# A change to a kernel

A Trainium2 kernel in raw Bass. Each change is traced through the code before it is run; then its result is given, and at the end why.

## The inputs

From the reference program:

~~~python
D_MODEL = 1024
BATCH = 1
SEQ = 512
DEPTH = 2
DEC_BATCH = 8
DEC_SEQ = 1
PAST_LEN = 4096
PAGE_SIZE = 128
N_EVEN = (DEPTH + 1) // 2
N_ODD = DEPTH // 2
D_A = D_MODEL // 2
D_B = D_MODEL // 2
N_HEADS = 8
HEAD_DIM = D_A // N_HEADS
N_KV_HEADS = 2
Q_PER_KV = N_HEADS // N_KV_HEADS
IDX_HEADS = 8
IDX_DIM = 64
TOPK_MAX = 256
Q_BLOCK = 128
N_BUCKETS = 32
REL_MAX_EXACT = N_BUCKETS // 2
REL_MAX_DIST = 128
RG_BLOCKS = 8
RG_BLOCK = D_B // RG_BLOCKS
RG_CONV = 4
RG_C = 8.0
D_C = D_MODEL
CHUNK = 128
C_GROUPS = 8
C_GROUP_DIM = D_C // C_GROUPS
D_FF = 256 * ((8 * D_MODEL // 3 + 255) // 256)
FFN_CONV = 3
EPS = 1e-6
AB_SPLITS = (N_HEADS * HEAD_DIM, N_KV_HEADS * HEAD_DIM, N_KV_HEADS * HEAD_DIM,
             IDX_HEADS * IDX_DIM, IDX_DIM, IDX_HEADS, D_B, D_B)
P_AB = sum(AB_SPLITS)
kernel_name = 'hybrid_dsa_rglru_gmlp_step'
~~~

The reference program's inputs, by name, type and shape:

~~~text
x_prompt: float32 [1, 512, 1024]
x_sample: float32 [8, 1, 1024]
cache_k: float32 [1, 320, 128, 2, 64]
cache_v: float32 [1, 320, 128, 2, 64]
cache_idx_k: float32 [1, 320, 128, 64]
state_rglru_h: float32 [1, 8, 512]
state_rglru_conv: float32 [1, 8, 3, 512]
state_ffn_conv: float32 [2, 8, 2, 2816]
page_table: int32 [8, 32]
norm_mix: float32 [2, 1024]
norm_ffn: float32 [2, 1024]
norm_final: float32 [1024]
rel_bias: float32 [32, 8]
w_in_ab: float32 [1, 1024, 2376]
w_out_ab: float32 [1, 1024, 1024]
rg_conv_w: float32 [1, 4, 512]
rg_conv_b: float32 [1, 512]
rg_wa: float32 [1, 8, 64, 64]
rg_ba: float32 [1, 512]
rg_wx: float32 [1, 8, 64, 64]
rg_bx: float32 [1, 512]
rg_lambda: float32 [1, 512]
w_in_c: float32 [1, 1024, 2048]
b_in_c: float32 [1, 2048]
sgu_norm: float32 [1, 1024]
sgu_w: float32 [1, 8, 128, 128]
sgu_b: float32 [1, 8, 128]
w_out_c: float32 [1, 1024, 1024]
ffn_w_up: float32 [2, 1024, 5632]
ffn_conv_w: float32 [2, 3, 2816]
ffn_conv_b: float32 [2, 2816]
ffn_w_down: float32 [2, 2816, 1024]
~~~

## The kernel

This version passes the check below. Parts that the changes do not touch are left out, as marked.

~~~python
import math
from contextlib import ExitStack
import numpy as np
import concourse.bass as bass
from concourse import mybir
ACT = mybir.ActivationFunctionType
ALU = mybir.AluOpType
AX = mybir.AxisListType
F32 = mybir.dt.float32
F32R = mybir.dt.float32r
BF16 = mybir.dt.bfloat16
I32 = mybir.dt.int32
P = 128
# ... lines 14 to 36 left out
NK = 2 * P + 1
NP = NK + 5
BIG = 1e30
OUT, GONE = -3.0e38, -3.4e38
# ... lines 41 to 44 left out
    at, out = 0, {}
# ... lines 46 to 67 left out
def build_step(nc, ins, outs):
    (wstream, x_t, vec, rg_w, h0, conv0, ffn0, pages, page2, cache_kv, cache_i, rel, rel4, sgu_w, sgu_b,
     sgu_w0, sgu_b0, c_ident, c_dist, c_blocks, c_pick, c_slots) = ins
    y_o, k_o, v_o, ki_o, h_o, c_o, cv_o, f_o = outs
    with ExitStack() as ctx:
        sem = lambda name: ctx.enter_context(nc.semaphore(name))
        base = 16512
        limit = nc.sbuf_usable_end
        def at(name, shape, dt, offset):
            size = int(np.prod(shape[1:])) * (2 if dt == BF16 else 4)
            assert offset % 32 == 0 and offset + size <= limit, (name, offset, size, limit)
            return nc.alloc_sbuf_tensor_at(name, shape, dt, offset=offset)
# ... lines 80 to 114 left out
        o_relu = o
# ... lines 116 to 121 left out
        o_wi = o
# ... lines 123 to 134 left out
        pp = at("pp", [P, 2, NK], F32, o); o += 2112
# ... lines 136 to 143 left out
        assert o <= o_tmp, (o, o_tmp)
        dist = at("dist", [32, 640], F32, o_gg)
        fneg = at("fneg", [8, 640], F32, o_gg + 2560)
        relt = at("relt", [32, 8], F32, o_gg + 5632)
        blocks = at("blocks", [P, 2, P], F32, o_gg + 5696)
        rr, ii, th = (at(n, [P, 4, T], F32, o_xn + 8320 * i) for i, n in enumerate(("rr", "ii", "th")))
        xc = at("xc", [P, 4, T], F32, o_tmp + 8192)
        q1 = at("q1", [P, 4, T], F32, o_xr)
        wax = at("wax", [P, 2, 4, P], F32, o_qi)
        ikt = [at(f"ikt{i}", [P, 4, P], F32, o_tmp + 2048 * i) for i in range(4)]
        kv = at("kv", [P, 4, 4, 2 * P], F32, o_ik)
        mrow = at("mrow", [P, DEC * 8], F32, o_relu + 7232)
        kst = at("kst", [P, DEC, 2 * P], F32, o_whl + SLAB * 4)
        o = o_whl + 3 * SLAB * 4
        qpad = at("qpad", [P, DEC * P + P], F32, o)
        dge = at("dge", [P, 16, 33], F32, o + 4608)
        pts = at("pts", [P, 4, P], F32, o + 4608)
        slots = at("slots", [P, 2 * P], F32, o + 6720)
        hot_b = at("hot_b", [P, 16, 32], F32, o_qi)
        hott = at("hott", [P, 2, NK], F32, o_qi + 2048)
        pickb = [at(f"pickb{n}", [P, P * (n + 1)], BF16, o_qi + 4128 + P * n * (n + 1)) for n in range(NCH)]
        identb = at("identb", [P, P], BF16, o_qi + 4128 + P * 20)
        o = o_tmp
        i1 = at("i1", [P, NK], I32, o)
        eq = at("eq", [P, NK], F32, o); o += 1056
        i2 = at("i2", [P, NK], I32, o)
        pre = at("pre", [P, NK], F32, o); o += 1056
        hi_k = at("hi_k", [P, NK], F32, o)
        diag = at("diag", [P, 2, P], F32, o)
        gt = at("gt", [P, NK], F32, o); o += 1056
        lo_k = at("lo_k", [P, NK], F32, o); o += 1056
        cmpb = at("cmpb", [P, NK], BF16, o); o += 544
        ptab = at("ptab", [P, NP], BF16, o); o += 544
        past_end = at("past_end", [P, 2 * P], BF16, o); o += 512
        inrow = at("inrow", [P, 2 * P], BF16, o); o += 512
        inrow2 = [at(f"inrow2_{n}", [P, 2 * P], BF16, o + 512 * n) for n in range(2)]; o += 1024
# ... lines 180 to 186 stand in the diff
        gab = at("gab", [P, 16, 2], F32, o); o += 128
        grow = at("grow", [P, 16], F32, o); o += 64
        gpos = at("gpos", [P, 16], F32, o); o += 64
        row2 = at("row2", [P, 16], I32, o); o += 64
        pnew = at("pnew", [P, 2, 32], F32, o); o += 256
        assert o <= o_wi + 2080
        sm = at("sm", [P, 32], F32, o_win)
        cell = lambda n, k=1: sm[:, n:n + k]
        zero1, mid1, quart1, t_hi, t_lo, need, base1, row_end = (cell(n) for n in range(8))
        bis_d = [cell(8), cell(9)]
        thr_u = [cell(18), cell(19)]
        s_min, s_sum, s_rec, last2 = cell(10, 2), cell(12, 2), cell(14, 2), cell(16, 2)
        picks = at("picks", [P, 2 * P + 32 + 33], F32, o_st)
        pick15 = picks[:, 0:2 * P].rearrange("p (n c) -> p n c", n=2)
        headsel, dthr = picks[:, 2 * P:2 * P + 32], picks[:, 2 * P + 32:2 * P + 65]
        o = o_st + 1408
        pt = at("pt", [P, DEC], I32, o)
        rows = at("rows", [P, DEC], I32, o + 32)
        h0s = at("h0s", [P, 4, DEC], F32, o + 64)
        cst = at("cst", [P, 4, 27], F32, o + 224)
        hst = at("hst", [P, 4, 1 + DEC], F32, o + 672)
        sameb = at("sameb", [P, P], BF16, o + 832)
        beforeb = at("beforeb", [P, P], BF16, o + 1088)
        pg2 = at("pg2", [P, 2], I32, o + 1344)
        pgi = at("pgi", [P, 2, 2], I32, o + 1376)
        pgf = at("pgf", [P, 2, 2], F32, o + 1408)
        pgc = at("pgc", [P, 2, 2], F32, o + 1440)
        cntb = at("cntb", [P, 8], BF16, o + 1472)
        epsc = at("epsc", [P, 1], F32, o_st + 1408 + 1600 + 128)
        lg = [at(f"lg{i}", [P, SEQ], F32, o_relu + 2048 * i) for i in range(2)]
        pr = [at(f"pr{i}", [P, SEQ], F32, o_relu + 4096 + 2048 * i) for i in range(2)]
        ptt = [at(f"ptt{i}", [P, SEQ], F32, o_xn + 24960 + 2048 * i) for i in range(2)]
        ao = [at(f"ao{i}", [P, 512], F32, o_xn + 24960 + 4096 + 2048 * i) for i in range(2)]
        vn = at("vn", [P, NCH, P], F32, o_kid)
        atr = at("atr", [P, 4, T], F32, o_xr)
# ... lines 222 to 236 left out
        w_hi, w_lo, slab_done = sem("w_hi"), sem("w_lo"), sem("slab_done")
        a_free, b_free = sem("a_free"), sem("b_free")
# ... lines 239 to 264 left out
        d_kvi, d_bytok, col_new, d_sc2, d_late = (sem("d_kvi"), sem("d_scores_by_token"), sem("col_new"), sem("d_sc2"),
                                                  sem("d_late"))
# ... lines 267 to 278 left out
        conv_rg, wax0, gate_mm = sem("conv_rg"), sem("wax_zero"), sem("gate_mm")
        sp_e, sp_z, sp_l, sp_c = sem("sp_e"), sem("sp_z"), sem("sp_l"), sem("sp_c")
        sig_done, th_done, ex_done, e_done, sqrt_done = (sem("sig_done"), sem("th_done"), sem("ex_done"),
# ... lines 282 to 313 left out
        for rnd in range(9, 13):
            ROUND[rnd] = (2 * (rnd - 9), 2 * (rnd - 9) + 1)
        for rnd in range(13, 17):
            ROUND[rnd] = (8 + 2 * (rnd - 13), 9 + 2 * (rnd - 13))
        for rnd in range(17, 33):
            ROUND[rnd] = (rnd - 1,)
        heads = lambda rnd: ROUND.get(rnd, ())
        LAST = {i // 8: rnd for rnd in ROUND for i in ROUND[rnd] if i % 8 == 7}
# ... lines 322 to 325 left out
        keys = ps[:, 7, 0:NK]
        tied, before_me = ps[:, 7, 264:265], ps[:, 7, 265:266]
        @block.sync
        def _(sp):
            sp.dma_start(vecs[:], vec).then_inc(d_vec, 16)
            def load(s, slot, n=8):
                sp.dma_start(w_raw[slot][:, 0:n, :],
                             wstream[s, :, 0:n * 256].rearrange("p (k c) -> p k c", c=256)).then_inc(landed[slot], 16)
            load(0, 0)
            for g in range(4):
                sp.dma_start(res[:, 2 * g:2 * g + 2, :], x_t[:, 2 * g:2 * g + 2, :]).then_inc(d_x[g], 16)
            for dst, src, done in ((relt, rel, d_tab), (dist, c_dist, d_tab), (ident, c_ident, d_c)):
                sp.dma_start(dst[:], src).then_inc(done, 16)
            load(1, 1)
            for dst, src, done in ((pt, pages, d_pt), (pg2, page2, d_const),
                                   (blocks, c_blocks, d_const), (picks, c_pick, d_const), (h0s, h0, d_rgs)):
                sp.dma_start(dst[:], src).then_inc(done, 16)
            for s in range(2, 10):
                sp.wait_ge(w_hi, s - 1)
                sp.wait_ge(w_lo, s - 1)
                load(s, s % 2)
                if s == 3:
                    sp.wait_ge(f_ev, 2)
                    sp.dma_start(scratch.ap(), fneg[:].rearrange("p (a c) -> p a c", a=1).broadcast_to((8, P, 640)))\
                        .then_inc(d_scr, 16)
                if s == 5:
                    sp.wait_ge(d_scr, 16)
                    for h in range(2):
                        sp.dma_start(tab[:].rearrange("p (j h) c -> p h j c", h=2)[:, h],
                                     bass.AP(scratch.ap().tensor, 4 * h * P * 640 + P - 1,
                                             [[639, P], [P * 640, 4], [1, SEQ]])).then_inc(d_tabs, 16)
                if s == 7:
                    sp.wait_ge(a_free, 4)
                    sp.wait_ge(b_free, 4)
                    sp.dma_start(k_o, kt[:]).then_inc(d_kvi, 16)
                    sp.dma_start(v_o, vt[:]).then_inc(d_kvi, 16)
                    sp.dma_start(ki_o, kid[0:64, :]).then_inc(d_kvi, 16)
            sp.wait_ge(w_hi, 9)
            sp.wait_ge(w_lo, 9)
# ... lines 365 to 380 stand in the diff
            sp.wait_ge(hst_done, 1)
            sp.dma_start(h_o, hst[:]).then_inc(d_out, 16)
            sp.dma_start(c_o, cst[:]).then_inc(d_out, 16)
            sp.wait_ge(x_lo, 16)
            sp.dma_start(st[:], ffn0[0]).then_inc(d_st, 16)
            def load_loop(first, n):
                with sp.Fori(0, n // 2) as i:
                    for r in range(2):
                        s = first + r + i * 2
                        sp.wait_ge(w_hi, s - 1)
                        sp.wait_ge(w_lo, s - 1)
                        src = wstream[bass.ds(s, 1), :, :].rearrange("a p (k c) -> p (a k) c", c=256)
                        sp.dma_start(w_raw[r][:], src).then_inc(landed[r], 16)
            def load_down(first):
                with sp.Fori(0, 2) as i:
                    for r in range(6):
                        s = first + r + i * 6
                        sp.wait_ge(w_hi, s - 1)
                        sp.wait_ge(w_lo, s - 1)
                        n = 6 if r % 3 == 2 else 8
                        src = wstream[bass.ds(s, 1), :, 0:n * 256].rearrange("a p (k c) -> p (a k) c", c=256)
                        sp.dma_start(w_raw[r % 2][:, 0:n, :], src).then_inc(landed[r % 2], 16)
            load_loop(12, S0["down0"] - 12)
            load_down(S0["down0"])
            sp.wait_ge(gbuf_free, NF + 2)
            sp.dma_start(f_o[0], ost[:]).then_inc(d_f0, 16)
            sp.wait_ge(h_lo, NF)
            sp.dma_start(st[:], ffn0[1]).then_inc(d_st, 16)
            load_loop(S0["in_c"], 8 + 4 + NF)
            load_down(S0["down1"])
            sp.wait_ge(gbuf_free, 2 * (NF + 2))
            sp.dma_start(f_o[1], ost[:]).then_inc(d_f0, 16)
            for k in range(KT_D):
                sp.wait_ge(y_done, k + 1)
                sp.dma_start(y_o[:, k, :], yt[:, k, :]).then_inc(d_out, 16)
            sp.wait_ge(d_f0, 32)
# ... lines 417 to 419 left out
        def _(act):
# ... lines 421 to 448 left out
            def gelu_of(g):
                act.wait_ge(b_free, g + 1)
# ... lines 451 to 462 left out
            for g in range(10):
                if g < 9:
                    if g >= 1:
                        act.wait_ge(slab_done, g)
# ... lines 467 to 491 left out
            for n in range(8):
                w, j = n % 2, n // 2
                act.wait_ge(gate_mm, n + 1)
                act.activation(halves((rr if w == 0 else ii)[:, j, :]), ps[:, 3 + 2 * (n % 2):5 + 2 * (n % 2), 0:HT],
                               ACT.Sigmoid, bias=col("rg_ba" if w == 0 else "rg_bx", j)).then_inc(sig_done, 1)
            act.wait_ge(sp_c, 1)
            act.wait_ge(sig_done, 8)
# ... lines 499 to 527 left out
            for rnd in range(9, NROUNDS):
                for i in heads(rnd):
                    p_exp(i)
                for i in heads(rnd - 1):
                    p_turned(i)
                for blk in range(NCH - 1):
                    if rnd == LAST[blk] + 4:
# ... lines 535 to 543 left out
            def sample_exp(n):
                act.wait_ge(smin_done, n + 1)
                act.activation(pp[:, n, :], ps[:, n, 0:NK], ACT.Exp, scale=-1.0, bias=s_min[:, n:n + 1],
# ... lines 547 to 565 left out
            act.wait_ge(slab_done, 10)
            act.wait_ge(pv_mm, 1)
            split(11, 1)
            def split_next(s, n=8):
                if s + 2 < NSLABS:
                    act.wait_ge(slab_done, s + 1)
# ... lines 572 to 575 left out
            def group_squares(name, norm, g):
                act.wait_ge(b_free, G0[name] + g + 1)
# ... lines 578 to 580 left out
            def out_stage(name, norm, fill):
# ... lines 582 to 584 left out
                act.wait_ge(slab_done, S0[name] + 4)
# ... lines 586 to 590 left out
            def up_stage(layer):
                name = f"up{layer}"
                with act.Fori(0, NF // 2) as i:
                    for r in range(2):
                        s = S0[name] + r + i * 2
                        f = layer * NF + r + i * 2
                        act.wait_ge(slab_done, s + 1)
# ... lines 598 to 629 left out
            for g in range(8):
# ... lines 631 to 642 left out
                if g == 7:
                    act.wait_ge(slab_done, S0["out_c"])
                    for k in range(2):
                        fill_high(4, k, ut[:, k, :], z_done, k + 1)
                act.wait_ge(b_free, G0["in_c"] + g + 1)
# ... lines 648 to 664 left out
        def _(pe):
            def use_slab(slot, parity, s, first, last, xhi, xlo, k0=0, nk=8, x_wait=None, middle=None):
# ... lines 667 to 683 left out
                ins.then_inc(slab_done, 1)
            def free(g):
                pe.wait_ge(a_free, g - 1)
                pe.wait_ge(b_free, g - 1)
# ... lines 688 to 704 left out
            def index_product(i):
                blk, h = i // 8 + 1, i % 8
                rows_ = slice(64 * (h % 2), 64 * (h % 2) + 64)
                if i == 0:
                    pe.wait_ge(a_free, 3)
                    pe.wait_ge(b_free, 3)
# ... lines 711 to 762 left out
                    if piece[1] < 8:
                        unit(u)
                    if piece[1] > 0:
                        score_unit(u - 1)
                if g == 9 and step == 12:
                    turn_values()
            def turn_values():
                pe.wait_ge(ev_a, NUNITS_I - 1)
                for n in range(NCH):
                    ins = pe.transpose(ps[:, 4, n * P:(n + 1) * P], vt[:, n * P:(n + 1) * P], ident[:])
                ins.then_inc(vn_tr, 1)
            def by_tiles(s, a_ready, b_ready, beside, g, x_wait=None):
                slot = s % 2
                pe.wait_ge(w_lo, s + 1)
                for t in range(2):
                    if g >= 1:
                        pe.wait_ge(a_free if t == 0 else b_free, a_ready if t == 0 else b_ready)
                    for k in range(8):
                        if x_wait is not None and t == 0:
                            pe.wait_ge(x_wait, k + 1)
                        wh = w_h[slot][:, k, t * P:(t + 1) * P]
                        wl = w_l[slot][:, k, t * P:(t + 1) * P]
                        for h in range(2):
                            out = ps[:, 2 * t + h, 0:HT]
                            pe.matmul(out, wh, xh[:, k, h * HT:(h + 1) * HT], start=(k == 0), stop=False)
                            pe.matmul(out, wh, xl[:, k, h * HT:(h + 1) * HT], start=False, stop=False)
                        for h in range(2):
                            ins = pe.matmul(ps[:, 2 * t + h, 0:HT], wl, xh[:, k, h * HT:(h + 1) * HT], start=False,
                                            stop=(k == 7))
                        if k == 7:
                            ins.then_inc(half_done if t == 0 else slab_done, 1)
                        beside(g, 8 * t + k)
            for g in range(10):
                by_tiles(g, g, g, beside, g, x_lo if g == 0 else None)
            pe.wait_ge(a_free, 10)
            pe.wait_ge(b_free, 10)
# ... lines 799 to 805 stand in the diff
                if n >= 2:
                    pe.wait_ge(sig_done, n - 1)
                for h in range(2):
# ... lines 809 to 815 stand in the diff
                    .then_inc(cnt_mm, 1)
            def p_pair(w):
                blk, nk = w // 4, P * (w // 4 + 1)
                if w == 0:
                    pe.wait_ge(pick_b, 2)
                if w == 1:
                    pe.wait_ge(vn_ev, 1)
                if w % 4 == 0 and blk >= 1:
                    pe.wait_ge(topk_done, blk)
                for i in (2 * w, 2 * w + 1):
                    m = i % 8
                    rows_ = slice(64 * (m % 2), 64 * (m % 2) + 64)
                    if i >= 3:
                        pe.wait_ge(lg_done, i - 2)
                    pe.matmul(ps[:, i % 3, 0:nk], qt[rows_, m // 2, blk * P:(blk + 1) * P], kt[rows_, 0:nk],
                              start=True, stop=False)
                for i in (2 * w, 2 * w + 1):
                    pe.matmul(ps[:, i % 3, 0:nk], identb[:], pickb[blk][:], start=False, stop=True).then_inc(qk_done, 1)
            def p_turn(i):
                pe.wait_ge(p_done, i + 1)
                if i >= 2:
                    pe.wait_ge(pt_ev, i - 1)
                for n in range(i // 8 + 1):
                    ins = pe.transpose(ps[:, 3 + i % 2, n * P:(n + 1) * P], pr[i % 2][:, n * P:(n + 1) * P], ident[:])
                ins.then_inc(pt_mm, 1)
            def p_values(i):
                blk, m = i // 8, i % 8
                pe.wait_ge(pt_ev, i + 1)
                if m == 0 and blk >= 2:
                    pe.wait_ge(at_ev, blk - 1)
                for n in range(blk + 1):
                    ins = pe.matmul(ps[:, 5 + blk % 2, 64 * m:64 * m + 64], ptt[i % 2][:, n * P:(n + 1) * P],
                                    vn[:, n, 64 * (m % 2):64 * (m % 2) + 64], start=(n == 0), stop=(n == blk))
                ins.then_inc(ap_mm, 1)
            def p_out(blk):
                pe.wait_ge(ao_done, blk + 1)
                for j in range(4):
                    ins = pe.transpose(ps[:, 5 + blk % 2, j * P:(j + 1) * P], ao[blk % 2][:, j * P:(j + 1) * P], ident[:])
                ins.then_inc(at_tr, 1)
            def p_work(rnd):
                for i in heads(rnd + 1):
                    if i % 2 == 0:
                        p_pair(i // 2)
                for i in heads(rnd - 1):
                    p_turn(i)
                for i in heads(rnd - 2):
                    p_values(i)
                for blk in range(NCH - 1):
                    if rnd == LAST[blk] + 4:
# ... lines 865 to 870 stand in the diff
            pe.matmul(tied, beforeb[:], cntb[:, 3:4], start=False, stop=True).then_inc(tie_mm, 1)
            p_work(32)
            pe.wait_ge(sel_cnt, 2)
            pe.matmul(before_me, beforeb[:], cntb[:, 4:5], start=True, stop=True).then_inc(base_mm, 1)
            for rnd in range(33, NROUNDS):
                p_work(rnd)
            pe.wait_ge(in_row, 2)
            for i in range(16):
                n, h, s4 = i // 8, i // 4 % 2, i % 4
                s = 4 * n + s4
                rows_ = slice(32 * (s // 2), 32 * (s // 2) + 32)
                if i < 3:
                    pe.wait_ge(lg_done, 32)
                else:
                    pe.wait_ge(g_free, i - 2)
                pe.matmul(ps[:, i % 3, 0:NP], inrow2[s % 2][rows_, h * P:(h + 1) * P], ptab[rows_, :], start=True,
                          stop=True).then_inc(g_mm, 1)
            p_out(NCH - 1)
            pe.wait_ge(hot_done, 1)
            pe.wait_ge(at_ev, NCH)
            for q in range(4):
                ins = pe.transpose(ps[:, 6, q * P:(q + 1) * P], hot_b[:, 4 * q:4 * q + 4, :].rearrange("p s j -> p (s j)"),
                                   ident[:])
            ins.then_inc(hot_mm, 1)
            def keys_turn(q):
                pe.wait_ge(kv_in[q], 64)
                if q < 2:
                    pe.wait_ge(pt_ev, 32)
                else:
                    pe.wait_ge(kt_ev, q - 1)
                for s4 in range(4):
                    ins = pe.transpose(ps[:, 3 + q % 2, s4 * P:(s4 + 1) * P], kv[:, q, s4, 0:P], ident[:])
                ins.then_inc(kt_mm, 1)
            def sample_logits(n):
                pe.wait_ge(hot_ev, 1)
                pe.wait_ge(kt_ev, 2 * n + 2)
# ... lines 907 to 909 left out
                pe.wait_ge(d_late, 32)
                pe.wait_ge(d_const, 48)
                out = ps[:, n, 0:NK]
                pe.matmul(out, relb[:], hott[:, n, :], start=True, stop=False)
                pe.matmul(out[:, 2 * P - 1:NK], pick15[:, n, :], last2, start=False, stop=False)
                for s4 in range(4):
                    s = 4 * n + s4
                    pe.matmul(out[:, 2 * P:NK], qpad[:, s * P:(s + 1) * P], kt[:, SEQ + s:SEQ + s + 1], start=False, stop=False)
# ... lines 918 to 945 left out
            def first_slabs(name, norm):
                g = G0[name]
                free(g)
                use_slab(0, 0, S0[name], True, True, xh, xl, x_wait=(x_lo, 8 * FILL[name]),
                         middle=lambda: stats(norm, (acc_done, 3 * norm + 3), (a_free, g), (b_free, g)))
# ... lines 951 to 987 left out
            def beside_u(g, step):
                if g == 4 and step == 9:
                    stats(3, (acc_done, 12), (a_free, G0["in_c"] + 4), (b_free, G0["in_c"] + 4))
# ... lines 991 to 1014 left out
            pe.wait_ge(b_free, G0["out_c"])
# ... lines 1016 to 1021 left out
        def _(dve):
# ... lines 1023 to 1068 left out
            def evac_b(g):
                dve.wait_ge(slab_done, g + 1)
# ... lines 1071 to 1083 left out
                ins.then_inc(b_free, 1)
# ... lines 1085 to 1133 left out
            def convolution():
                dve.wait_ge(a_free, 8)
                dve.wait_ge(b_free, 8)
# ... lines 1137 to 1161 left out
                ts(pgi[:, 0, :], pg2[:], 4, None, ALU.logical_shift_right)
                ch.link(ts(pgi[:, 1, :], pg2[:], 15, None, ALU.bitwise_and))
                ch.link(dve.tensor_copy(pgf[:], pgi[:]))
                ts(pgc[:, 0, :], pgf[:, 0, :], float(16 * P), None, ALU.mult)
                ch.link(ts(pgc[:, 1, :], pgf[:, 1, :], float(P), None, ALU.mult))
            def page_terms_out():
                dve.tensor_copy(ptab[:, NK:NK + 1], col("chunk", 0))
                dve.tensor_copy(ptab[:, NK + 1:NK + 3], pgc[:, :, 0])
                tt(ptab[:, NK + 3:NK + 4], pgc[:, 0, 1:2], pgc[:, 0, 0:1], ALU.subtract)
                ch.link(tt(pgf[:, 0, 0:1], pgc[:, 1, 1:2], pgc[:, 1, 0:1], ALU.subtract))
                ts(ptab[:, NK + 4:NK + 5], pgf[:, 0, 0:1], float(-P), None, ALU.add).then_inc(page_terms, 1)
            rounds = {4: (0, 0, 4), 5: (4, 6, 2), 6: (4, 5, 2), 7: (4, 6, 3), 8: (0, 0, 1), 9: (4, 3, 0)}
            q = 0
            for g in range(10):
                if g < 9:
                    split(g + 1, (g + 1) % 2)
                if g == 0:
                    norm_scale(0)
                    dve.wait_ge(d_pt, 16)
                    ts(rows[:], pt[:], 4.0, col("row_mod4", 0), ALU.mult, ALU.add).then_inc(rows_done, 1)
                if g == 3:
                    dve.wait_ge(wi_tr, 1)
                    dve.tensor_copy(win[:], ps[:, 7, 0:32].rearrange("p (n h) -> p n h", h=8)).then_inc(wi_nat, 1)
                    dve.wait_ge(wi_nat, 1)
                    for i in range(12):
                        if i == 5:
                            evac_a(g)
                        accumulate(i)
                if g == 4:
                    sample_operands()
                    for i in range(12, 24):
                        if i == 20:
                            evac_a(g)
                        accumulate(i)
                    dve.wait_ge(wib_mm, 1)
                    dve.tensor_copy(wib[:].rearrange("p b h -> p (b h)"), ps[:, 7, 0:64]).then_inc(wib_ev, 1)
# ... lines 1198 to 1203 stand in the diff
                    if half == 1 and g not in (3, 4):
                        evac_a(g)
                    if g >= 4:
                        topk_rounds(q, rounds[g][half])
                        q += rounds[g][half]
                    for b in range(DEC):
                        if sample_scored(b) == 2 * g + half:
                            last = score(b)
                if g == 9:
                    dve.wait_ge(vn_tr, 1)
                    dve.wait_ge(d_kvi, 48)
                    dve.tensor_copy(vn[:].rearrange("p n c -> p (n c)"), ps[:, 4, :]).then_inc(vn_ev, 1)
                evac_b(g)
                if g == 6:
                    page_columns()
                if g >= 4:
                    topk_rounds(q, rounds[g][2])
                    q += rounds[g][2]
# ... lines 1222 to 1228 stand in the diff
            page_terms_out()
            assert q == 3 * ROUNDS
            dve.wait_ge(pstep, 2)
            for n in range(2):
                wide = qpad[:, 4 * P * n:4 * P * n + 640].rearrange("p (s c) -> p s c", c=160)
                for h in range(2):
                    part = slice(64 * h, 64 * h + 64)
                    ins = dve.tensor_copy(wide[part, :, 4 * h:4 * h + 4],
                                          qt[part, :, SEQ + 4 * n:SEQ + 4 * n + 4].rearrange("p j s -> p s j"))
            ins.then_inc(qpad_done, 1)
            def key_halves():
                bits = sc2[:].bitcast(I32)
                dve.wait_ge(d_sc2, 32)
                ch.link(ts(sc2[:], sc2[:], 0.0, None, ALU.add))
                ch.link(ts(i1[:], bits, 31, -2 ** 31, ALU.arith_shift_right, ALU.bitwise_or))
                ch.link(tt(i2[:], bits, i1[:], ALU.bitwise_xor))
                ch.link(ts(i1[:], i2[:], 16, 65535, ALU.logical_shift_right, ALU.bitwise_and))
                dve.tensor_copy(keys, i1[:])
                dve.tensor_copy(hi_k[:], i1[:])
                ch.link(ts(i2[:], i2[:], 65535, None, ALU.bitwise_and))
                ch.link(dve.tensor_copy(lo_k[:], i2[:]))
            weight = lambda k: float(2 ** (15 - k)) if k < 16 else 0.0
            threshold = lambda k: mid1 if k == 0 else quart1 if k == 1 else thr_u[k % 2]
            def compare(rnd):
                half, k = divmod(rnd, 16)
                if k >= 2:
                    dve.wait_ge(u_done_b, 15 * half + k - 1)
                stt(cmpb[:], keys, zero1 if k == 0 else bis_d[(rnd - 1) % 2], threshold(k).broadcast_to((P, NK)),
                    ALU.subtract, ALU.is_ge, accum_out=cntb[:, rnd % 2:rnd % 2 + 1]).then_inc(cmp_done, 1)
                if k >= 1:
                    stt(thr_u[(k + 1) % 2], threshold(k), weight(k + 1) - weight(k), bis_d[(rnd - 1) % 2], ALU.add,
                        ALU.add).then_inc(u_done_b, 1)
            def decide(rnd):
                dve.wait_ge(cnt_mm, rnd + 1)
                ch.link(ts(bis_d[rnd % 2], counts[:, rnd % 2:rnd % 2 + 1], TOPK_S - 0.5, weight(rnd % 16), ALU.is_ge,
                           ALU.mult))
            def found(dst, half):
                dve.wait_ge(u_done_b, 15 * (half + 1))
                ch.link(tt(dst, thr_u[0], bis_d[1], ALU.add))
            def rg_share(j):
                dve.wait_ge(th_done, j + 1)
                dve.wait_ge(ex_done, j + 1)
                stt(th[:, j, :], q1[:, j, :], 1.0, th[:, j, :], ALU.add, ALU.mult).then_inc(e_done, 1)
            def rg_scan():
                dve.wait_ge(ex_done, 8)
                dve.wait_ge(u_done, 4)
                for j in range(4):
                    dve.tensor_tensor_scan(xc[:, j, 0:SEQ], rr[:, j, 0:SEQ], ii[:, j, 0:SEQ], 0.0, ALU.mult, ALU.add)\
                        .then_inc(hs_done, 1)
                dve.wait_ge(d_rgs, 16)
                ch.link(tt(xc[:, :, SEQ:T], rr[:, :, SEQ:T], h0s[:], ALU.mult))
                tt(xc[:, :, SEQ:T], xc[:, :, SEQ:T], ii[:, :, SEQ:T], ALU.add).then_inc(hs_done, 1)
            def p_logits(i):
                blk, m, nk = i // 8, i % 8, P * (i // 8 + 1)
                if i == 0:
                    dve.wait_ge(d_tabs, 32)
                dve.wait_ge(qk_done, i + 1)
                if i >= 2:
                    dve.wait_ge(p_done, i - 1)
                dve.tensor_tensor_reduce(lg[i % 2][:, 0:nk], ps[:, i % 3, 0:nk], tab[:, m, SEQ - nk:SEQ], 1.0, 3.4e38,
                                         ALU.add, ALU.min, nmin[:, i % 2:i % 2 + 1]).then_inc(lg_done, 1)
            def p_divide(blk):
                dve.wait_ge(ap_mm, 8 * (blk + 1))
                dve.wait_ge(p_done, 8 * (blk + 1))
                ch.link(dve.reciprocal(sumr[:, blk, :], sumr[:, blk, :]))
                tt(ao[blk % 2][:].rearrange("p (h d) -> p h d", d=64),
                   ps[:, 5 + blk % 2, :].rearrange("p (h d) -> p h d", d=64),
                   sumr[:, blk, :].rearrange("p (h a) -> p h a", a=1).broadcast_to((P, 8, 64)), ALU.mult).then_inc(ao_done, 1)
            key_halves()
# ... lines 1298 to 1305 stand in the diff
                for i in heads(rnd):
                    p_logits(i)
                decide(rnd)
                if rnd == 15:
                    found(t_hi, 0)
                    ch.link(ts(hi_k[:], hi_k[:], t_hi, 65536.0, ALU.subtract, ALU.mult))
                    ch.link(tt(keys, hi_k[:], lo_k[:], ALU.add))
            found(t_lo, 1)
            all_ones = ones[:, 0:1].broadcast_to((P, NK))
            ts(gt[:], keys, t_lo, 0.0, ALU.is_gt, ALU.add, accum_out=cntb[:, 2:3])
            ts(eq[:], keys, t_lo, 0.0, ALU.is_equal, ALU.add, accum_out=cntb[:, 3:4]).then_inc(sel_cnt, 1)
            dve.wait_ge(sel_cnt, 1)
            ch.link(dve.tensor_tensor_scan(pre[:], all_ones, eq[:], 0.0, ALU.mult, ALU.add))
            p_logits(31)
            dve.wait_ge(tie_mm, 1)
            ch.link(ts(need, tied, -1.0, float(TOPK_S), ALU.mult, ALU.add))
            ch.link(stt(pre[:], pre[:], need, eq[:], ALU.is_le, ALU.mult))
            stt(eq[:], pre[:], 0.0, gt[:], ALU.add, ALU.add, accum_out=cntb[:, 4:5]).then_inc(sel_cnt, 1)
            dve.wait_ge(sel_cnt, 2)
            ch.link(dve.tensor_tensor_scan(pre[:], all_ones, eq[:], 0.0, ALU.mult, ALU.add))
            for n in range(2):
                dve.tensor_copy(hott[:, n, 2 * P:NK], col("new0", 0))
            ts(last2[:, 0:1], eq[:, 2 * P:NK], BIG, None, ALU.mult)
            ts(last2[:, 1:2], eq[:, 2 * P:NK], -BIG, BIG, ALU.mult, ALU.add).then_inc(last_done, 1)
            dve.wait_ge(base_mm, 1)
            dve.wait_ge(page_terms, 1)
            dve.wait_ge(d_late, 32)
            ts(base1, before_me, 0.0, None, ALU.add)
            ch.link(stt(row_end, before_me, 0.0, cntb[:, 4:5], ALU.add, ALU.add))
            ts(ptab[:, 0:NK], pre[:], base1, None, ALU.add)
            ch.link(ts(past_end[:], slots[:], row_end, None, ALU.is_ge))
            ch.link(stt(inrow[:], slots[:], base1, past_end[:], ALU.is_ge, ALU.subtract))
            for n in range(2):
                ts(inrow2[n][:], inrow[:], col("even", n), None, ALU.mult).then_inc(in_row, 1)
            for i in range(16):
                h, q = i // 4 % 2, i // 4
# ... lines 1342 to 1344 left out
                ts(cmpb[:], ps[:, i % 3, 0:NK], col("slot", h), 0.0, ALU.is_le, ALU.add, accum_out=loc[:, i:i + 1])
                dve.tensor_copy(gcol[:, i, :], ps[:, i % 3, NK:NP]).then_inc(g_free, 1)
# ... lines 1347 to 1360 left out
            def sample_least(n):
                dve.wait_ge(sl_mm, n + 1)
                dve.tensor_reduce(s_min[:, n:n + 1], ps[:, n, 0:NK], AX.X, ALU.min).then_inc(smin_done, 1)
            def sample_weights(n):
                dve.wait_ge(sexp_done, n + 1)
                ch.link(dve.reciprocal(s_rec[:, n:n + 1], s_sum[:, n:n + 1]))
                ts(pnew[:, n, :], headsel, pp[:, n, 2 * P:NK], s_rec[:, n:n + 1], ALU.mult, ALU.mult)
# ... lines 1368 to 1388 left out
            def add_group(name, g):
                dve.wait_ge(slab_done, S0[name] + (g + 1) * (3 if name[:4] == "down" else 1))
# ... lines 1391 to 1394 left out
                ins.then_inc(b_free, 1)
# ... lines 1396 to 1403 left out
            def out_stage(name, norm, fill, gains):
                for g in range(4):
# ... lines 1406 to 1408 left out
                    if g == 1:
                        dve.wait_ge(b_free, G0[name] + 2)
                        dve.wait_ge(x_lo, 8 * fill)
                        scaled(norm, fill, gains, (0, 1, 2))
                    if g == 3:
                        dve.wait_ge(b_free, G0[name] + 4)
# ... lines 1415 to 1420 left out
            def up_stage(layer):
                name = f"up{layer}"
                dve.wait_ge(d_st, 16 * (layer + 1))
                with dve.Fori(0, NF // 2) as i:
                    ch.enter(i, 4)
                    for r in range(2):
# ... lines 1427 to 1429 left out
                        dve.wait_ge(slab_done, s + 1)
# ... lines 1431 to 1436 left out
                        tt(halves(hf[r][:]), u, halves(rstd[:]), ALU.mult).then_inc(b_free, 1)
# ... lines 1438 to 1446 left out
                        dve.wait_ge(b_free, g + 1)
# ... lines 1448 to 1451 left out
            def down_stage(layer, norm):
                name = f"down{layer}"
                for q in range(12):
# ... lines 1455 to 1459 left out
                    if q % 3 == 2 and layer == 0:
                        dve.wait_ge(b_free, G0[name] + g + 1)
# ... lines 1462 to 1476 left out
            def gate(k):
                dve.wait_ge(gelu_b, 2 + 8 + k + 1)
                dve.wait_ge(mix_ev, k + 1)
                tt(ut[:, k, SEQ:T], ut[:, k, SEQ:T], zs[:, k, :], ALU.mult)
                tt(ut[:, k, 0:SEQ], ut[:, k, 0:SEQ], vtc[:, k, 0:SEQ], ALU.mult).then_inc(z_done, 1)
            for g in range(8):
                dst, j = (vtc, 2 * g) if g < 4 else (ut, 2 * g - 8)
                for t in range(2):
# ... lines 1485 to 1487 left out
                    else:
                        dve.wait_ge(slab_done, S0["in_c"] + g + 1)
                    tt(halves(dst[:, j + t, :]), grp(g % 2 if g < 4 else 0, t), halves(rstd[:]), ALU.mult)\
                        .then_inc(a_free if t == 0 else b_free, 1)
# ... lines 1492 to 1504 left out
                    if g == 7 and t == 0:
                        gate(4)
                        gate(5)
# ... lines 1508 to 1511 left out
                if g == 5:
                    gate(0)
                    gate(1)
                if g == 6:
                    gate(2)
                    gate(3)
            gate(6)
            gate(7)
# ... lines 1520 to 1526 left out
        def _(pool):
# ... lines 1528 to 1534 left out
            pool.memset(pick[0][:], 0.0).then_inc(pstep, 1)
            pool.memset(xr[:, :, 0:3], 0.0)
            pool.wait_ge(pstep, 1)
            pool.affine_select(out=pick[0][:], in_=pick[0][:], compare_op=ALU.is_ge, fill=BIG, base=0,
                               pattern=[[-1, P]], channel_multiplier=1).then_inc(causal, 1)
            pool.wait_ge(d_const, 48)
            pool.tensor_copy(sameb[:], blocks[:, 0, :])
            pool.tensor_copy(beforeb[:], blocks[:, 1, :]).then_inc(blocks_b, 1)
            for j in range(4):
                pool.dma_start(xr[:, j, 3 + SEQ:].rearrange("p (b c) -> p b c", c=4)[:, :, 0:3], conv0[:, j])\
                    .then_inc(d_rgc, 16)
            pool.wait_ge(rows_done, 1)
            for b in range(2):
                gather(ik, cache_i, b, s_ik)
            pool.memset(qibd[:], 0.0).then_inc(d_bef0, 1)
            for blk in range(1, NCH):
                pool.wait_ge(score_acc, 8 * blk)
                part = pick[blk][:, blk * P:(blk + 1) * P]
                pool.affine_select(out=part, in_=part, compare_op=ALU.is_ge, fill=OUT, base=0,
                                   pattern=[[-1, P]], channel_multiplier=1).then_inc(causal, 1)
            pool.wait_ge(prep, 1)
            pool.wait_ge(idx_mm, 24)
            pool.memset(wax[:], 0.0).then_inc(wax0, 1)
            for b in range(2, 7):
                pool.wait_ge(tr_done, 4 * (b - 1))
                gather(ik, cache_i, b, s_ik)
            pool.wait_ge(a_free, 8)
            pool.wait_ge(b_free, 8)
            pool.wait_ge(d_rgc, 64)
            pool.tensor_copy(cst[:, :, 0:3], xr[:, :, SEQ:SEQ + 3])
            quads = xr[:, :, 3 + SEQ:].rearrange("p j (b c) -> p j b c", c=4)
            for j in range(4):
                ins = pool.tensor_copy(cst[:, j, 3:].rearrange("p (b c) -> p b c", c=3), quads[:, j, :, 1:4])
            ins.then_inc(xr_st, 1)
            pool.wait_ge(tr_done, 24)
            gather(ik, cache_i, 7, s_ik)
            pool.wait_ge(sc_all, 1)
            pool.affine_select(out=sc[:, :, NT - 1], in_=sc[:, :, NT - 1], compare_op=ALU.is_ge, fill=OUT,
                               base=-(P - 1), pattern=[[0, DEC]], channel_multiplier=1).then_inc(sc_all, 1)
            pool.wait_ge(gate_mm, 8)
            pool.wait_ge(causal, NCH)
            pool.tensor_copy(identb[:], ident[:]).then_inc(pick_b, 1)
            pool.tensor_copy(pickb[0][:], pick[0][:]).then_inc(pick_b, 1)
            pool.wait_ge(slab_done, 10)
            pool.memset(qpad[:], 0.0).then_inc(pstep, 1)
            pool.wait_ge(conv_rg, 4)
            pool.wait_ge(sig_done, 8)
            for j in range(4):
                pool.tensor_tensor(ii[:, j, :], ii[:, j, :], xc[:, j, :], ALU.mult).then_inc(ix_done, 1)
            pool.wait_ge(sqrt_done, 1)
            pool.wait_ge(ix_done, 4)
            for j in range(4):
                pool.tensor_tensor(ii[:, j, :], ii[:, j, :], th[:, j, :], ALU.mult).then_inc(u_done, 1)
            for q in range(4):
                pool.wait_ge(rows2_done, q + 1)
                for s4 in range(4):
                    i = 4 * q + s4
                    pool.indirect_dma_start(out=kv[:, q, s4, :], out_offset=None, in_=cache_kv,
                                            in_offset=bass.IndirectOffsetOnAxis(ap=row2[:, i:i + 1], axis=0)).then_inc(kv_in[q], 16)
            pool.wait_ge(hs_done, 5)
            pool.tensor_copy(hst[:], xc[:, :, SEQ - 1:T]).then_inc(hst_done, 1)
            pool.wait_ge(gelu_b, 2)
            for j in range(4):
                pool.tensor_tensor(gg[:, j, :], gg[:, j, :], xc[:, j, :], ALU.mult).then_inc(rg_done, 1)
            pool.wait_ge(rg_done, 4)
            for k in range(4):
                fill_low(1, k, gg[:, k, :], None, 0)
            for j in range(4):
                pool.wait_ge(ap_hi, j + 1)
                pool.tensor_tensor(xl[:, 4 + j, 0:SEQ], atr[:, j, 0:SEQ], xh[:, 4 + j, 0:SEQ].bitcast(F32), ALU.subtract)\
                    .then_inc(ap_lo, 1)
            def up_stage(layer, fill, norm):
                for k in range(KT_D):
                    fill_low(fill, k, xn[k % 3][:], None, 0)
                pool.wait_ge(stat_mm, norm + 1)
                pool.wait_ge(d_st, 16 * (layer + 1))
                pool.wait_ge(d_out, 16 * 2)
                if layer == 1:
                    pool.wait_ge(d_f0, 16)
# ... lines 1614 to 1642 left out
def shape_constants():
# ... lines 1644 to 1660 left out
    slots = np.repeat(np.arange(2 * P, dtype=np.float32)[None], P, 0)
# ... lines 1662 to 1664 left out
    return ident, dist, blocks, picks, slots, np.concatenate([mod4, extra], 1)
def kernel(**a):
# ... lines 1667 to 1692 left out
    ident, dist, blocks, picks, slots, columns = shape_constants()
    rel4 = np.zeros((P, P), np.float32)
    for s4 in range(4):
        rel4[32 * s4:32 * s4 + 32, 32 * s4:32 * s4 + 8] = a["rel_bias"]
# ... lines 1697 to 1700 left out
    inputs = {
# ... lines 1702 to 1713 left out
        "rel4": rel4,
# ... lines 1715 to 1718 left out
        "c_ident": ident, "c_dist": dist, "c_blocks": blocks, "c_pick": picks, "c_slots": slots,
# ... lines 1720 to 1740 left out
~~~

## The check

Each version is built for the chip and then run in the instruction-level simulator with its race detector on. The run must end, and the outputs must be finite and agree with the reference within bounds. A version can fail by a data race, a semaphore race, a deadlock, NaN or inf, wrong values, a read of memory that it has not written, or a refusal by the build. The simulator fills memory that was never written with NaN and refuses most reads of bytes that still belong to an earlier tile.

## Change 1, to the kernel above

~~~diff
--- before.py
+++ after.py
@@ -180,7 +180,7 @@
         o1 = at("o1", [P, DEC, 8], F32, o); o += 256
         relb = at("relb", [P, P], F32, o); o += 512
         assert o <= o_tmp + 8192
-        sc2 = at("sc2", [P, NK], F32, o_wi)
+        sc2 = at("sc2", [P, NK], F32, o_relu)
         o = o_wi + 1056
         loc = at("loc", [P, 16], F32, o); o += 64
         gcol = at("gcol", [P, 16, 5], F32, o); o += 320
@@ -365,16 +365,15 @@
             load(10, 0)
             sp.wait_ge(sc_all, 2)
             sp.dma_start(bass.AP(by_token.ap().tensor, 0, [[NT, P], [NT * P, DEC], [1, NT]]), sc[:]).then_inc(d_bytok, 16)
-            sp.wait_ge(slab_done, 10)
-            sp.dma_start(slots[:], c_slots).then_inc(d_late, 16)
-            sp.dma_start(relb[:], rel4).then_inc(d_late, 16)
-            sp.wait_ge(b_free, 10)
             sp.wait_ge(col_new, 1)
             sp.wait_ge(d_bytok, 16)
             sp.dma_start(sc2[:, 0:2 * P].rearrange("p (q t) -> p q t", t=RUN),
                          bass.AP(by_token.ap().tensor, 0, [[8 * NT, P], [NT, 8], [1, RUN]])).then_inc(d_sc2, 16)
             sp.dma_start(sc2[15::16, 2 * P:NK], bass.AP(by_token.ap().tensor, NT * P - 1, [[NT * P, DEC], [1, 1]]),
                          allow_slow_non_contiguous=True).then_inc(d_sc2, 16)
+            sp.wait_ge(slab_done, 10)
+            sp.dma_start(slots[:], c_slots).then_inc(d_late, 16)
+            sp.dma_start(relb[:], rel4).then_inc(d_late, 16)
             sp.wait_ge(w_hi, 10)
             sp.wait_ge(w_lo, 10)
             load(11, 1)
@@ -799,7 +798,7 @@
             pe.wait_ge(d_wax, 64)
             pe.wait_ge(sc_free, 8)
             pe.wait_ge(ev_a, NUNITS_I)
-            for n in range(8):
+            def gate(n):
                 w, j = n % 2, n // 2
                 if w == 0:
                     pe.wait_ge(conv_rg, j + 1)
@@ -809,7 +808,8 @@
                     ins = pe.matmul(ps[:, 3 + 2 * (n % 2) + h, 0:HT], wax[:, w, j, :],
                                     xc[:, j, h * HT:(h + 1) * HT], start=True, stop=True)
                 ins.then_inc(gate_mm, 1)
-            pe.wait_ge(sig_done, 8)
+            gate(0)
+            gate(1)
             def count(n):
                 pe.wait_ge(cmp_done, n + 1)
                 pe.matmul(counts[:, n % 2:n % 2 + 1], sameb[:], cntb[:, n % 2:n % 2 + 1], start=True, stop=True)\
@@ -865,6 +865,10 @@
                         p_out(blk)
             for rnd in range(32):
                 count(rnd)
+                if rnd < 6:
+                    gate(rnd + 2)
+                if rnd == 7:
+                    pe.wait_ge(sig_done, 8)
                 p_work(rnd)
             pe.wait_ge(sel_cnt, 1)
             pe.matmul(tied, sameb[:], cntb[:, 2:3], start=True, stop=False)
@@ -1198,6 +1202,7 @@
                     dve.wait_ge(wib_ev, 1)
                 if g == 5:
                     decay_constants()
+                    dve.memset(sc2[:, 2 * P:NK], OUT).then_inc(col_new, 1)
                 if g == 8:
                     convolution()
                 for half in range(2):
@@ -1222,7 +1227,6 @@
             last.then_inc(sc_all, 1)
             dve.wait_ge(a_free, 10)
             dve.wait_ge(b_free, 10)
-            dve.memset(sc2[:, 2 * P:NK], OUT).then_inc(col_new, 1)
             dve.memset(zero1, 0.0)
             dve.memset(mid1, 32768.0)
             ch.link(dve.memset(quart1, 16384.0))
@@ -1298,8 +1302,8 @@
             dve.wait_ge(blocks_b, 1)
             for rnd in range(32):
                 compare(rnd)
-                if 2 <= rnd < 6:
-                    rg_share(rnd - 2)
+                if 7 <= rnd < 11:
+                    rg_share(rnd - 7)
                 for blk in range(NCH - 1):
                     if rnd == LAST[blk] + 3:
                         p_divide(blk)
~~~

### Trace

1. The hunks in order.
- `sc2`, [P, 257] F32 (1028 bytes), moves from `o_wi` to `o_relu`.
- SP: the `slots` and `relb` loads move behind both `sc2` loads, and `wait_ge(b_free, 10)` goes. `slab_done` 10 still guards `slots` and `relb`.
- PE: the eight-trip gate loop becomes `gate(n)` (banks 3 to 6, `gate_mm`). Only `gate(0)` and `gate(1)` are issued up front, and the `sig_done` 8 wait goes from there.
- PE count loop: `gate(rnd + 2)` is issued for rnd 0 to 5, and the `sig_done` 8 wait is placed at rnd 7.
- DVE: `memset(sc2[:, 2 * P:NK], OUT)` with `col_new` moves to g == 5 and leaves the place after the slab loop.
- DVE: `rg_share(0..3)` moves from rounds 2..5 to rounds 7..11, the last one exclusive.

2. Does `sc2` at `o_relu` meet a later tenant? `lg[0]` spans `o_relu` to +2048 and covers all 1028 bytes. `pr` starts at +4096 and `mrow` at +7232, both clear. `lg[0]` is first written by `p_logits(0)` in round 9, on DVE. The last reads of `sc2` are in `key_halves()`, also on DVE, and `ch.link(tt(i2[:], bits, i1[:], ALU.bitwise_xor))` is linked before any round. That overlap closes.

3. Does the early memset meet an earlier tenant? The accumulations end with `for i in range(12, 24)` at g == 4, and the memset follows at g == 5 on the same engine. DVE's `wait_ge(wib_ev, 1)` at the end of g == 4, on a copy issued after them, puts the printed accumulations behind it. The declarations of the tiles between `o_relu` and `o_wi` are left out, and so is the body of `score`. Whether sample scoring writes byte 1024 there after g == 5 cannot be read, and nothing is concluded from it.

4. SP order. `sp.wait_ge(sc_all, 2)` needs the last sample score on DVE and then Pool's `affine_select`. The by-token store follows, and `d_bytok` 16 precedes the read back from DRAM. The Trainium skill's DMA page says that the same queue does not order such a pair but the full completion count does, so this wait is the right one. `col_new` 1 orders the memset before the DMA that writes rows 15::16 of the last column. `key_halves` waits `d_sc2` 32, which is both loads. The removed `b_free` wait has no printed role for the new `sc2` bytes. `relb` lies at `o_tmp` + 7616 to 8128, over `ikt[3]` (6144 to 8192), and still waits for `slab_done` 10 as before. No fault is printed here.

5. PSUM with the late gates. `gate(n)` writes banks 3, 4 for even n and 5, 6 for odd n. `gate(2)` waits `sig_done` 1 and `gate(7)` waits `sig_done` 6, so each pair of banks has been read by its sigmoid before reuse. The counts go with the selection work, and its printed views `keys`, `tied` and `before_me` are all in bank 7. `p_pair(0)` comes at rnd 8 in banks 0 and 1; `p_turn(0)` comes at rnd 10 in bank 3. The `sig_done` 8 wait at rnd 7 precedes both. The first gates follow `b_free` 10, which follows DVE's copy of `vn` out of bank 4. Bank use is sound if the program runs.

6. Who waits for all eight gates? ACT waits `gate_mm, n + 1` one at a time, which suits a spread issue. Pool has, unchanged:
`pool.wait_ge(gate_mm, 8)`
`pool.wait_ge(causal, NCH)`
then `identb`, `pickb[0]`, `pool.wait_ge(slab_done, 10)` and `pool.memset(qpad[:], 0.0).then_inc(pstep, 1)`. That wait protects `identb` and `pickb`, which lie at `o_qi` + 4128 and up, near `wax` at `o_qi`. Does anything before PE's later gates depend on this memset?

7. Follow `pstep`. The printed increments are the memset of `pick[0]` (value 1) and the memset of `qpad` (value 2). DVE has, after its slab loop and `page_terms_out()`:
`dve.wait_ge(pstep, 2)`
then the copies into `qpad`, and only later `key_halves()` and the round loop with `compare(rnd)`. Its wait exists for the `qpad` zeroes, which are the second increment. A few Pool lines before the `pick[0]` memset are left out. An increment there would let Pool's own `wait_ge(pstep, 1)` pass before `pick[0]` is cleared, so the two printed ones are the consistent count.

8. Run PE by hand. `gate(0)` and `gate(1)` raise `gate_mm` to 2. The loop then enters rnd 0 and calls `count(0)` first: `pe.wait_ge(cmp_done, n + 1)`, that is `cmp_done` 1. Only after it comes `gate(2)`. The printed increment of `cmp_done` is in `compare`, and its first call is `compare(0)` on DVE.

9. Close the chain.
- PE at `count(0)` needs `cmp_done` 1 from `compare(0)`.
- DVE stands at `dve.wait_ge(pstep, 2)`, ahead of `compare(0)`, with `pstep` at 1.
- Pool stands at `pool.wait_ge(gate_mm, 8)`, ahead of the `qpad` memset, with `gate_mm` at 2.
- `gate_mm` 3 needs `gate(2)`, behind `count(0)` on PE. The eighth needs `gate(7)` at rnd 5, which needs `cmp_done` 6.

ACT passes `gate_mm` 1 and 2, raises `sig_done` to 2 and stops at `gate_mm` 3. It cannot release any of the three.

Before the change all eight gates were issued ahead of `count(0)` and needed only `conv_rg` and `sig_done`, so Pool was released without DVE's rounds. The cycle is new and holds on every schedule, since each wait is in program order on its own engine.

10. The remaining place is `rg_share(0)` at round 7. It waits `th_done` 1 and `ex_done` 1, which ACT gives after `sig_done` 8. PE issues `gate(7)` at rnd 5, before `count(6)` and `count(7)`, so the move of `rg_share` matches the spread gates. It adds no second cycle, but round 7 is never reached.

11. Ranking. The cycle PE `cmp_done` 1, DVE `pstep` 2, Pool `gate_mm` 8 is certain on the printed lines. A clash at `o_relu` with a tile whose declaration is left out is only possible, though it would come earlier in time. The forecast is a hang after the ten slabs, with `gate_mm` at 2 and no comparison round begun.

Verdict before the run: it deadlocks (chance of passing: 3 in 100).

### Result

The version deadlocked.

~~~text
DeadlockException: Deadlock detected!
simulate(): machine quiescent with 25 timeline(s) still parked — deadlock:
  core 0 I-263: parked on SemWait { wait: SyncWait { sync_type: semaphore, id: 133, ant_name: Some("hst_done"), wait_mode: sem_ge_imm, wait_value: Some(1), wait_reg: None }, receive_overhead_ns: 0 }
  core 0 I-2827: parked on SemWait { wait: SyncWait { sync_type: semaphore, id: 180, ant_name: Some("cmp_done"), wait_mode: sem_ge_imm, wait_value: Some(1), wait_reg: None }, receive_overhead_ns: 29 }
  core 0 I-720: parked on SemWait { wait: SyncWait { sync_type: semaphore, id: 212, ant_name: Some("gate_mm"), wait_mode: sem_ge_imm, wait_value: Some(3), wait_reg: None }, receive_overhead_ns: 8 }
  core 0 I-7327: parked on SemWait { wait: SyncWait { sync_type: semaphore, id: 146, ant_name: Some("pstep"), wait_mode: sem_ge_imm, wait_value: Some(2), wait_reg: None }, receive_overhead_ns: 7 }
[cut]
~~~

## Trying a fix

Steps 7 to 9 found this fault. The message parks PE on `cmp_done` 1, ACT on `gate_mm` 3 and DVE on `pstep` 2. Pool's line is cut. The `qpad` memset needs only `slab_done` 10, so it can precede Pool's `gate_mm` 8 wait and free DVE with the gates still spread.

~~~diff
--- before.py
+++ after.py
@@ -1576,10 +1576,10 @@
             pool.affine_select(out=sc[:, :, NT - 1], in_=sc[:, :, NT - 1], compare_op=ALU.is_ge, fill=OUT,
                                base=-(P - 1), pattern=[[0, DEC]], channel_multiplier=1).then_inc(sc_all, 1)
+            pool.wait_ge(slab_done, 10)
+            pool.memset(qpad[:], 0.0).then_inc(pstep, 1)
             pool.wait_ge(gate_mm, 8)
             pool.wait_ge(causal, NCH)
             pool.tensor_copy(identb[:], ident[:]).then_inc(pick_b, 1)
             pool.tensor_copy(pickb[0][:], pick[0][:]).then_inc(pick_b, 1)
-            pool.wait_ge(slab_done, 10)
-            pool.memset(qpad[:], 0.0).then_inc(pstep, 1)
             pool.wait_ge(conv_rg, 4)
             pool.wait_ge(sig_done, 8)
~~~

`slab_done` 10 comes before the gates on PE, so `pstep` 2 no longer depends on them. DVE reaches `compare(0)`, PE passes `count(0)` and issues the other gates by round 5, and Pool then gives `pick_b` before `p_pair(0)` at round 8. No count changes. The remaining risk is a fault the hang hid: a left-out tenant of `o_relu`, or a left-out ACT wait that clashes with the later `rg_share`. A pass is more likely than not. Chance of passing: 74 in 100.

The patched version passed the check.

The run confirms that the move ends the cycle, with the gates still spread. The patched version was not run on a chip. The patch cures the fault and gives up no part of the change. That the `qpad` memset "needs only `slab_done` 10" rests partly on left-out lines about that memory; the race detector found nothing against it. DVE's `pstep` wait and its `qpad` copies could instead move behind the rounds, which is untested.

## Why change 1 failed

Each engine meets its waits in program order, so waits that form a ring across engines can never be met. The order is in the code. In the original kernel Pool's wait for the full gate count was harmless, because all eight gates preceded the first count. The Trainium skill's page on debugging hangs names unsatisfiable semaphore waits as a usual cause, so a chip would hang too (not run).

The trace in hindsight. The forecast was right. Step 9 decided it, with steps 6 to 8 supplying the sides.

Step 6 has no ground for "That wait protects `identb` and `pickb`" in the nearness of `wax`: `wax` takes 4096 bytes from `o_qi` and the lowest `pickb` starts at `o_qi` + 4128, so the two do not overlap. Whether the wait guards those bytes against another reader rests on left-out lines. The patched version keeps the wait, behind the `qpad` memset.

Step 9 is false in "needed only `conv_rg` and `sig_done`": `d_wax` 64, `sc_free` 8 and `ev_a` also stood ahead of the gates. None is shown to depend on the rounds.

Steps 3 and 11 left a clash at `o_relu` open over left-out lines. The patched version keeps `sc2` there and the early memset and passes, so the simulator found no such fault. Step 7 assumed no unseen `pstep` increment; the park at 2 agrees.

To carry over. When work on one engine is spread into a loop that handshakes with a second engine, list every wait on the count of that work, and check that no engine holds such a wait ahead of something the loop needs before the trip that raises the count that far.
